# A change to a kernel

A Trainium2 kernel in raw Bass. Each change is traced through the code before it is run; then its result is given, and at the end why.

## The inputs

From the reference program:

~~~python
D_MODEL = 1024
BATCH = 1
SEQ = 1024
DEPTH = 1
DEC_BATCH = 1
DEC_SEQ = 64
PAST_LEN = 128
CHUNK = 64
SB_HEADS = 8
SB_HEAD_DIM = 128
SB_WIDTH = SB_HEADS * SB_HEAD_DIM
Q_BLOCK = 128
HG_HEADS = 8
HG_KEY_DIM = 128
HG_VAL_DIM = 128
HG_KEY_WIDTH = HG_HEADS * HG_KEY_DIM
HG_VAL_WIDTH = HG_HEADS * HG_VAL_DIM
HG_BLOCK = CHUNK // 4
LB_FLOOR = 1e-30
N_EXPERTS = 64
TOP_K = 8
N_GROUPS = 8
TOPK_GROUPS = 4
D_EXPERT = 256
D_SHARED = 256
ROUTE_SCALE = 2.5
EXPERT_BLOCK = 128
NEG_BIG = -1e9
ALPHA = (2 * DEPTH) ** 0.25
BETA = (8 * DEPTH) ** -0.25
LN_EPS = 1e-5
RMS_EPS = 1e-6
IN_SPLITS = (SB_WIDTH, SB_WIDTH, SB_WIDTH, HG_KEY_WIDTH, HG_KEY_WIDTH, HG_VAL_WIDTH, HG_VAL_WIDTH, D_MODEL, D_MODEL)
IN_WIDTH = sum(IN_SPLITS)
kernel_name = "stickbreak_hgrn2_moe_deepnorm_stream"
F32 = jnp.float32
_drawn_inputs = setup_inputs
def setup_inputs(seed: int = 0) -> dict:
    key = jax.random.key(seed)
    ks = jax.random.split(key, 24)
    def nrm(k, shape, scale):
        return jax.random.normal(k, shape, F32) * scale
    col_scale = jnp.asarray(np.concatenate(
        [np.full((s,), BETA if i in (2, 5) else 1.0, np.float32) for i, s in enumerate(IN_SPLITS)]))
    return {
        "x_prompt": nrm(ks[0], (BATCH, SEQ, D_MODEL), 1.0),
        "x_sample": nrm(ks[1], (DEC_BATCH, DEC_SEQ, D_MODEL), 1.0),
        "cache_sb_k": nrm(ks[2], (DEPTH, DEC_BATCH, PAST_LEN, SB_HEADS, SB_HEAD_DIM), 1.0),
        "cache_sb_v": nrm(ks[3], (DEPTH, DEC_BATCH, PAST_LEN, SB_HEADS, SB_HEAD_DIM), BETA),
        "state_hgrn": nrm(ks[4], (DEPTH, DEC_BATCH, HG_HEADS, HG_KEY_DIM, HG_VAL_DIM), 0.5),
        "ln_in_g": 1.0 + nrm(ks[5], (D_MODEL,), 0.02),
        "ln_in_b": nrm(ks[6], (D_MODEL,), 0.02),
        "w_in": nrm(ks[7], (DEPTH, D_MODEL, IN_WIDTH), D_MODEL ** -0.5) * col_scale,
        "w_out": nrm(ks[8], (DEPTH, SB_WIDTH, D_MODEL), SB_WIDTH ** -0.5 * BETA),
        "hg_norm": 1.0 + nrm(ks[9], (DEPTH, HG_VAL_DIM), 0.02),
        "hg_lb_logits": nrm(ks[10], (DEPTH, HG_KEY_WIDTH), 0.1),
        "ln1_g": 1.0 + nrm(ks[11], (DEPTH, D_MODEL), 0.02),
        "ln1_b": nrm(ks[12], (DEPTH, D_MODEL), 0.02),
        "w_router": nrm(ks[13], (DEPTH, D_MODEL, N_EXPERTS), D_MODEL ** -0.5),
        "router_bias": nrm(ks[14], (DEPTH, N_EXPERTS), 0.01),
        "w_exp_gate": nrm(ks[15], (DEPTH, N_EXPERTS, D_MODEL, D_EXPERT), D_MODEL ** -0.5),
        "w_exp_up": nrm(ks[16], (DEPTH, N_EXPERTS, D_MODEL, D_EXPERT), D_MODEL ** -0.5),
        "w_exp_down": nrm(ks[17], (DEPTH, N_EXPERTS, D_EXPERT, D_MODEL), D_EXPERT ** -0.5 * BETA),
        "w_sh_gate": nrm(ks[18], (DEPTH, D_MODEL, D_SHARED), D_MODEL ** -0.5),
        "w_sh_up": nrm(ks[19], (DEPTH, D_MODEL, D_SHARED), D_MODEL ** -0.5),
        "w_sh_down": nrm(ks[20], (DEPTH, D_SHARED, D_MODEL), D_SHARED ** -0.5 * BETA),
        "ln2_g": 1.0 + nrm(ks[21], (DEPTH, D_MODEL), 0.02),
        "ln2_b": nrm(ks[22], (DEPTH, D_MODEL), 0.02),
    }
def setup_inputs(seed=0):
    import zlib
    import numpy as np
    out = dict(_drawn_inputs(seed))
    spreads = {}
    factors = {'cache_sb_k': 3.578, 'state_hgrn': 8.0, 'hg_norm': 3.02, 'ln2_g': 2.749, 'ln2_b': 2.828}
    for name, (base, spread) in spreads.items():
        noise = np.random.default_rng([zlib.crc32(name.encode()), seed]).standard_normal(out[name].shape)
        drawn = base * np.exp(spread * noise) if base else spread * noise
        out[name] = __import__('jax').numpy.asarray(drawn.astype(out[name].dtype))
    for name, factor in factors.items():
        out[name] = (out[name] * factor).astype(out[name].dtype)
    return out
~~~

## The kernel

This version passes the check below. Parts that the changes do not touch are left out, as marked.

~~~python
from contextlib import ExitStack
import concourse.bass as bass
import numpy as np
from concourse import mybir
F32 = mybir.dt.float32
I32 = mybir.dt.int32
U32 = mybir.dt.uint32
F32R = mybir.dt.float32r
ACT = mybir.ActivationFunctionType
ALU = mybir.AluOpType
AX = mybir.AxisListType
P = 128
D = 1024
KT = D // P
SEQ, DEC, PAST = 1024, 64, 128
T = SEQ + DEC
NT = (T + P - 1) // P
HEADS = 8
NE, NGRP, TOPG, TOPK = 64, 8, 4, 8
EPG = NE // NGRP
FE = 256
ROUTE_SCALE = 2.5
NEG_BIG = -1e9
ALPHA = 2.0 ** 0.25
LN_EPS, RMS_EPS = 1e-5, 1e-6
LB_FLOOR = 1e-30
SCALE = P ** -0.5
# ... lines 28 to 33 stand in the diff
RANK_CAPS = [(4, 192), (10, 176), (28, 160), (40, 152), (50, 144), (NE, 128)]
PLACE_CAP = [next(cap for end, cap in RANK_CAPS if r < end) for r in range(NE)]
LEAST = min(PLACE_CAP)
OVB = max(min(n * -(-(T - LEAST) // P), (T * TOPK - n * (LEAST + 1)) // P + n) for n in range(1, NE + 1)
          if n * (LEAST + 1) <= T * TOPK)
SLOTS = NE * CAP + OVB * P
# ... lines 40 to 42 left out
(C_SQ, C_SK, C_SV, C_HQ, C_HF, C_HI, C_HG, C_GS, C_GH) = range(0, 9 * D, D)
def rows(t):
    return P if t < NT - 1 else T - P * (NT - 1)
def absolute(dve, out, x):
    return dve.scalar_tensor_tensor(out=out, in0=x, scalar=-1.0, in1=x, op0=ALU.mult, op1=ALU.max)
class Chain:
    def __init__(self, eng, sem):
        self.eng, self.sem, self.n = eng, sem, 0
    def __call__(self, ins):
        self.n += 1
        ins.then_inc(self.sem, 1)
        self.eng.wait_ge(self.sem, self.n)
class Phase:
    def __init__(self, nc, names, software_dma=()):
        self.nc, self.stack = nc, ExitStack()
        self.sems = [self.stack.enter_context(nc.semaphore(n)) for n in names.split()]
        self.queued = [self.sems[names.split().index(n)] for n in software_dma]
    def __enter__(self):
        self.block_ctx = self.nc.Block()
        return self.block_ctx.__enter__(), self.sems
    def __exit__(self, *a):
        self.block_ctx.__exit__(*a)
        self.nc.all_engine_barrier()
        for s in self.queued:
            self.nc.gpsimd.dma_reset(range(s.num, s.num + 1))
            self.nc.gpsimd.sem_clear(s)
        numbers = sorted(s.num for s in self.sems)
        starts = [n for n in numbers if n - 1 not in numbers]
        for n in starts:
            self.nc.sync.sem_clear(range(n, min(k for k in range(n, 257) if k not in numbers)))
        self.nc.all_engine_barrier()
        self.stack.close()
# ... lines 75 to 91 left out
def build(nc, a, o):
    ctx = ExitStack()
    with ctx:
        def sb(name, shape, dt=F32):
            return ctx.enter_context(nc.sbuf_tensor(name, shape, dt))
        def dram(name, shape, dt=F32):
            return nc.dram_tensor(name, shape, dt, kind="Internal").ap()
        xn_d = dram("xn_d", [NT * P, D])
        h2_d = dram("h2_d", [T, D])
        mT_d = dram("mT_d", [P, HEADS, T])
        ps = ctx.enter_context(nc.psum_tensor("ps", [P, 8, 512], F32))
        ident = sb("ident", [P, P])
        ones = sb("ones", [P, P])
        st = sb("st", [P, 2, 20])
        before = sb("before", [P, P])
        place, order = sb("place", [P, NE]), sb("order", [P, NE], I32)
        tok_d = dram("tok_d", [SLOTS, 2], U32)
        plan_d = dram("plan_d", [OVB + 1, 1], I32)
        gates_d = dram("gates_d", [T, NE])
        only_d = dram("only_d", [OVB, NE])
        ys_d = dram("ys_d", [T, D])
        dest_d = dram("dest_d", [P, NT, TOPK], U32)
# ... lines 114 to 120 stand in the diff
            xT = [msb(name, [P, KT, T], F32R) for name in ("xTh", "xTl")]
            woh, wol = (x[:, :, 0:D] for x in xT)
            with ExitStack() as c2:
                trir = c2.enter_context(nc.sbuf_tensor("trir", [P, 2, P], F32R))
                cap = c2.enter_context(nc.sbuf_tensor("cap", [P, P], F32))
                masks = c2.enter_context(nc.sbuf_tensor("masks", [P, NL + 1, P], F32))
                lbc = c2.enter_context(nc.sbuf_tensor("lbc", [P, 4, HEADS], F32))
# ... lines 128 to 139 stand in the diff
def constants(nc, ident, ones, before):
    with Phase(nc, "set_up") as (block, (set_up,)):
        @block.gpsimd
        def _(pool):
            pool.memset(ident[:, :], 0.0).then_inc(set_up, 1)
# ... lines 145 to 149 left out
            pool.affine_select(out=ident[:, :], in_=ident[:, :], compare_op=ALU.not_equal, fill=1.0, base=0,
                               pattern=[[-1, P]], channel_multiplier=1).then_inc(set_up, 1)
            pool.wait_ge(set_up, 5)
class Weights:
    def __init__(self, nc, name):
        self.nc, self.name = nc, name
    def __enter__(self):
        self.stack = ExitStack()
        self.raw = self.stack.enter_context(self.nc.sbuf_tensor(self.name + "_raw", [P, 2, KT, P], F32))
# ... lines 159 to 230 left out
def mixer(nc, a, o, xn_d, st, xT, woh, wol, ps, ident, ones, before, trir, cap, masks, lbc, small, mT_d):
# ... lines 232 to 241 left out
    with ExitStack() as c:
        def sb(name, shape, dt=F32):
            return c.enter_context(nc.sbuf_tensor(name, shape, dt))
        w = c.enter_context(Weights(nc, "w_mix"))
        qT, kT, rT, bT, kh, tmp, lsa, hg, gh, gs, oT, osbT = (
# ... lines 247 to 257 left out
        with ExitStack() as entry_only:
            xr = entry_only.enter_context(nc.sbuf_tensor("xr_m", [P, 4, D], F32))
            g_in, b_in = (entry_only.enter_context(nc.sbuf_tensor(n + "_m", [P, D], F32)) for n in ("g_in", "b_in"))
# ... lines 261 to 264 left out
        with Phase(nc, "arrived0 arrived1 rounded split mm_done act_read dve_read hn_in ck_in cv_in s_in v_out k_out s_out m_out "
# ... lines 266 to 276 left out
            arrived = (arrived0, arrived1)
            x_in, x_out = (xr0, xr1, xr2, xr3), (xs0, xs1, xs2, xs3)
# ... lines 279 to 320 left out
            def _(sp):
                def load(g):
                    kind, h = S.groups[g]
                    if g >= 2:
                        sp.wait_ge(split, g - 1)
                    c0 = COLUMNS[kind] + h * P
                    sp.dma_start(w.raw[:, g % 2, :, :], a["w_in"][0].rearrange("(k p) n -> p k n", p=P)[:, :, c0:c0 + P]) \
                        .then_inc(arrived[g % 2], 16)
# ... lines 329 to 412 left out
            def _(pe):
# ... lines 414 to 446 left out
                def attention(h):
# ... lines 448 to 464 left out
                    def shape(n):
# ... lines 466 to 589 left out
            def _(act):
# ... lines 591 to 628 left out
                def attention(h):
                    u0 = NU * h
                    def shape(n):
# ... lines 632 to 776 left out
            def _(dve):
# ... lines 778 to 815 left out
                def attention(h):
                    u0 = NU * h
                    def shape(n):
# ... lines 819 to 1039 left out
            def _(pool):
# ... lines 1041 to 1160 left out
                assert n == CONSTANTS
                for i in range(*S.pre):
                    split_due(i)
                for h in range(HEADS):
# ... lines 1165 to 1171 stand in the diff
            return c.enter_context(nc.sbuf_tensor(name, shape, dt))
        mT = sb("mTo", [P, 2, HEADS, P])
        mh, ml = (sb(n, [P, 2, HEADS, P], F32R) for n in ("mTh", "mTl"))
        gcol, bcol = sb("gcol1", [P, D]), sb("bcol1", [P, D])
        y = sb("y1", [P, 2, D])
        xT = sb("h2T", [P, KT, T])
        wr, rb = sb("wr", [P, KT, NE]), sb("rb", [P, NE])
        wg, wu, wd = sb("swg", [P, KT, FE]), sb("swu", [P, KT, FE]), sb("swd", [P, 2, D])
        hT, sl, ys = sb("shT", [P, 2, T]), sb("ssl", [P, 2, 368]), sb("ys", [P, 2, D])
        gates, chosen = sb("gates", [P, NT, NE]), sb("chosen", [P, NT, NE])
        picks = sb("picks", [P, NT, TOPK], U32)
# ... lines 1183 to 1191 left out
        pairs = sb("pairs", [P, NT, TOPK, 2], U32)
        dest = sb("dest", [P, NT, TOPK], U32)
        num = sb("num", [P, 4, NE])
# ... lines 1195 to 1197 left out
        hot, prod = sb("hot", [P, TOPK, NE]), sb("prod_", [P, TOPK, NE])
        pf, df = sb("pf", [P, TOPK]), sb("df", [P, TOPK])
# ... lines 1200 to 1202 left out
        tie, key, more, fewer, room, limit = (hot[:, k, :] for k in range(6))
        OB, TB, RB, POS, G, U = (0, 1), 2, 4, 5, 6, 7
        NUM, BASE, STEP, _ = (num[:, k, :] for k in range(4))
        gu = [(f, ci) for ci in range(3) for f in range(2)]
# ... lines 1207 to 1218 stand in the diff
            def _(sp):
                def m_load(t):
                    m = rows(t)
                    if t >= 2:
                        sp.wait_ge(m_low, t - 1)
                    sp.dma_start(mT[:, t % 2, :, 0:m], mT_d[:, :, t * P:t * P + m]).then_inc(m_in[t % 2], 16)
                def x_load(t):
                    m = rows(t)
                    if t >= 2:
                        sp.wait_ge(stored[t % 2], 16 * (t // 2))
                        sp.wait_ge(t_done, t - 1)
                    sp.dma_start(y[:m, t % 2, :], xn_d[t * P:t * P + m, :]).then_inc(x_in[t % 2], 16)
# ... lines 1231 to 1238 left out
                sp.wait_ge(pooled, 4)
                sp.dma_start(tok_d.rearrange("(p n) o -> p (n o)", p=P), fill[:, :]).then_inc(filled, 16)
                for dst, n in ((wg, "w_sh_gate"), (wu, "w_sh_up"), (wd, "w_sh_down")):
                    sp.dma_start(dst[:, :, :], a[n][0].rearrange("(k p) n -> p k n", p=P)).then_inc(w_in, 16)
                for t in range(NT):
                    m = rows(t)
                    if t + 2 < NT:
                        m_load(t + 2)
                    sp.wait_ge(y_ready, t + 1)
# ... lines 1248 to 1253 stand in the diff
                sp.dma_start(picks_d[:, :, :], picks[:, :, :]).then_inc(kept, 16)
# ... lines 1255 to 1267 stand in the diff
            def _(pe):
                def project(t, b):
                    m = rows(t)
                    if b == 0:
# ... lines 1272 to 1277 left out
                    mm.then_inc(mm_done, 1)
                def turn(t):
                    m = rows(t)
                    pe.wait_ge(y_ready, t + 1)
# ... lines 1282 to 1285 left out
                    mm.then_inc(t_done, 1)
                def scores(t):
# ... lines 1288 to 1291 left out
                    if t:
                        pe.wait_ge(s_done, t)
# ... lines 1294 to 1375 left out
                counts()
                gate_up(5)
                shared(5)
# ... lines 1379 to 1384 stand in the diff
                def sums(t):
                    m = rows(t)
                    stt = st[:m, t % 2, :]
                    dve.wait_ge(x_in[t % 2], 16 * (t // 2 + 1))
                    for b in range(2):
                        half = y[:m, t % 2, cols(b)]
                        dve.wait_ge(mm_done, 2 * t + b + 1)
# ... lines 1392 to 1485 left out
                def blocks():
                    dve.wait_ge(ordered, 1)
# ... lines 1488 to 1497 left out
                    ch(dve.tensor_tensor(cnt[:, 0, :], ps[:, RB, 0:NE], room[:, :], ALU.subtract))
                    for k in range(-(-(T - LEAST) // P)):
# ... lines 1500 to 1507 left out
                    ch(dve.tensor_scalar(STEP, cnt[:, 1, :], float(P), float(NE * CAP), ALU.mult, ALU.add))
                    ch(dve.tensor_tensor(STEP, STEP, limit[:, :], ALU.subtract))
                    ch(dve.tensor_scalar(cnt[:, 0, :], cnt[:, 3, :], rowf[:, 0:1], None, ALU.is_le))
                    ch(dve.tensor_reduce(planf[:, 0:1], cnt[:, 0, :], AX.X, ALU.add))
                    ch(dve.tensor_scalar(planf[:, 0:1], planf[:, 0:1], float(NE - 1), None, ALU.min))
# ... lines 1513 to 1518 stand in the diff
                ch(dve.tensor_copy(NUM, numi[:, :]))
                ch(dve.tensor_copy(rowf[:, 0:1], rowi[:, :]))
                ch(dve.tensor_scalar(BASE, NUM, float(CAP), None, ALU.mult))
# ... lines 1522 to 1539 left out
                route(NT - 1)
                slots(NT - 2)
                hidden(4)
                slots(NT - 1)
# ... lines 1544 to 1549 stand in the diff
                    m = rows(t)
                    act.wait_ge(t_done, t + 1)
                    for b in range(2):
                        act.activation(xT[:, 4 * b:4 * b + 4, t * P:t * P + m],
# ... lines 1554 to 1558 left out
                def sigmoid(t):
# ... lines 1560 to 1563 left out
                    act.activation(s[:m, t % 2, :], ps[:m, RB, 0:NE], ACT.Sigmoid).then_inc(s_done, 1)
                def silu(n):
                    f, ci = gu[n]
                    c0, cw = CHUNKS[ci]
                    act.wait_ge(g_done, n + 1)
                    if n >= 2:
                        act.wait_ge(h_done, n - 1)
                    act.activation(sl[:, n % 2, 0:cw], ps[:, G, 0:cw], ACT.Silu).then_inc(sl_done, 1)
                def rows_out(t):
                    m = rows(t)
                    act.wait_ge(d_done, 2 * t + 1)
                    if t >= 2:
                        act.wait_ge(y_out[t % 2], 16 * (t // 2))
# ... lines 1577 to 1615 left out
                    rows_out(t)
                    store(t)
                silu(4)
                silu(5)
# ... lines 1620 to 1627 stand in the diff
                    m = rows(t)
                    tile = [x[:, t % 2, :, 0:m] for x in (mT, mh, ml)]
                    pool.wait_ge(m_high, t + 1)
                    split_low(pool, tile[2], tile[0], tile[1]).then_inc(m_low, 1)
                def shift(t):
                    m = rows(t)
                    pool.wait_ge(scaled, t + 1)
                    pool.tensor_tensor(y[:m, t % 2, :], y[:m, t % 2, :], bcol[:m, :], ALU.add).then_inc(y_ready, 1)
                def send(t):
                    m = rows(t)
                    pool.wait_ge(dest_done, t + 1)
                    if t == 0:
                        pool.wait_ge(filled, 16)
                    for k in range(TOPK):
                        pool.indirect_dma_start(out=tok_d[:, :], out_offset=bass.IndirectOffsetOnAxis(ap=dest[:m, t, k:k + 1], axis=0),
                                                in_=pairs[:m, t, k, :], in_offset=None, bounds_check=last_slot,
                                                oob_is_err=False).then_inc(sent, 16)
                last_slot = pool.to_reg(SLOTS - 1)
                pool.memset(fill[:, :], NOBODY).then_inc(pooled, 1)
                pool.iota(tokens[:, :], pattern=[[P, NT]], base=0, channel_multiplier=1).then_inc(pooled, 1)
                pool.iota(numi[:, :], pattern=[[1, NE]], base=0, channel_multiplier=0).then_inc(pooled, 1)
                pool.iota(rowi[:, :], pattern=[[0, 1]], base=0, channel_multiplier=1).then_inc(pooled, 1)
                pool.wait_ge(m_low, 1)
                low(1)
                for x in (picks[:, NT - 1, :], dest[:, NT - 1, :], pairs[:, NT - 1, :, :]):
                    pool.memset(x, 0).then_inc(pooled, 1)
                pool.memset(earlier[:, :, :], 1.0).then_inc(pooled, 1)
                pool.wait_ge(pooled, 8)
                pool.affine_select(out=earlier[:, :, :], in_=earlier[:, :, :], compare_op=ALU.is_ge, fill=0.0, base=-1,
                                   pattern=[[1, NGRP], [-1, NGRP]], channel_multiplier=0).then_inc(pooled, 1)
                pool.wait_ge(par_in, 32)
                for t in range(NT):
                    if t >= 1 and t + 1 < NT:
                        low(t + 1)
                    shift(t)
                    if t >= 4:
# ... lines 1664 to 1671 stand in the diff
    tiles = [1 + (n > 0) for n in second]
# ... lines 1673 to 1687 stand in the diff
        xhl = sb("xghl", [P, KT, 2 * CAP], F32R)
# ... lines 1689 to 1701 stand in the diff
                x = a[n][0, bass.ds(e, 1)]
# ... lines 1703 to 1709 stand in the diff
            def low_part(dve, which, e):
                raw, hi, lo = ((wg, wgh, wgl), (wu, wuh, wul), (wd, wdh, wdl))[which]
                dve.wait_ge(high[which], e + 1)
                split_low(dve, lo[:, :, :], raw[:, e % 2, :, :], hi[:, :, :]).then_inc(low[which], 1)
            def transposed(e):
                cap, c2 = PLACE_CAP[e], second[e]
                out = [(xhl[:, :, 0:P], xhl[:, :, cap:cap + P], ps[:, TB:TB + 2, :].rearrange("p b (k n) -> p (b k) n", n=P))]
                if c2:
                    out.append((xhl[:, :, P:cap], xhl[:, :, cap + P:2 * cap],
                                ps[:, TB + 2, 0:KT * c2].rearrange("p (k n) -> p k n", n=c2)))
                return out
            def hidden_parts(e, first, at):
                b, c2 = e % 2, second[e]
                src = hT[:, 0:2 * PLACE_CAP[e]].rearrange("p (f n) -> p f n", f=2)
                out = [(first[:, b, :, :], src[:, :, 0:P])]
                if c2:
                    out.append((h2[:, b, :, at:at + c2], src[:, :, P:]))
                return out
            def row_tiles(e):
                return ((0, P), (1, second[e]))[:tiles[e]]
# ... lines 1730 to 1736 stand in the diff
                        expert[e] = sp.value_load(order[0:1, e:e + 1], min_val=0, max_val=NE - 1)
                    weights = source(names[which], expert[e])
                    if which == DOWN:
                        sp.dma_start(raw[:, e % 2, :, :], weights).then_inc(arrived[e % 2], 16)
# ... lines 1741 to 1751 stand in the diff
                            sp.wait_ge(low[which], e + 1)
                            load(which, e + 2)
# ... lines 1754 to 1773 stand in the diff
                                                oob_is_err=False).then_inc(x_in[b], 16)
                def add(e):
                    b = e % 2
                    pool.wait_ge(y_ready, 2 * upto[e + 1])
                    if second[e]:
                        pool.wait_ge(y_merged, 2 * doubles[e + 1])
                    if e:
                        pool.wait_ge(stored[1 - b], 16 * of_buffer[1 - b][e])
# ... lines 1782 to 1789 stand in the diff
                    add(e)
                for b in range(2):
                    pool.wait_ge(stored[b], 16 * of_buffer[b][NE])
            @block.tensor
            def _(pe):
                def turn(e):
                    b, c2 = e % 2, second[e]
                    pe.wait_ge(x_in[b], 16 * of_buffer[b][e + 1])
                    if e:
                        pe.wait_ge(x_low, upto[e])
                    for k in range(KT):
                        mm = pe.transpose(ps[:, TB + k // 4, k % 4 * P:(k % 4 + 1) * P], xg[:, b, 0, k * P:(k + 1) * P], ident[:, :])
                    if c2:
                        for k in range(KT):
                            mm = pe.transpose(ps[:, TB + 2, k * c2:(k + 1) * c2], xg[:c2, b, 1, k * P:(k + 1) * P], ident[:c2, :c2])
                    mm.then_inc(t_done, 1)
                def gate_up(e):
                    cap = PLACE_CAP[e]
                    pe.wait_ge(x_low, upto[e + 1])
                    for which, wh, wl, bank, done in ((GATE, wgh, wgl, GB, g_done), (UP, wuh, wul, UB, u_done)):
                        pe.wait_ge(low[which], e + 1)
                        for f in range(2):
                            if bank + f:
                                wait_copied(e - 2, DB.index(bank + f))
                            elif e:
                                pe.wait_ge(gu_sum, 2 * e)
# ... lines 1816 to 1822 left out
                def wait_copied(e, n):
                    if e >= 0:
                        pe.wait_ge(y_ready, 2 * upto[e] + min(n + 1, 2 * tiles[e]))
                        if n >= 2 and second[e]:
                            pe.wait_ge(y_merged, 2 * doubles[e] + n - 1)
                def down(e, following):
                    b, cap = e % 2, PLACE_CAP[e]
                    pe.wait_ge(low[DOWN], e + 1)
                    pe.wait_ge(h_done, upto[e + 1])
                    for n in range(2 * tiles[e]):
                        j, q = divmod(n, 2)
                        m = second[e]
                        if following and n in (1, 2):
                            pe.wait_ge(gu_sum, 2 * e + n + 2)
                        if e and n == 0:
                            wait_copied(e - 1, 0)
                        for f in range(2):
                            high_w, low_w = (x[:, f, q * 512:(q + 1) * 512] for x in (wdh, wdl))
                            if j:
                                both = h2[:, b, f, 0:LOW + m]
                                pe.matmul(ps[:LOW + m, DB[n], :], both, low_w, start=f == 0, stop=False)
                                mm = pe.matmul(ps[:LOW + m, DB[n], :], both, high_w, start=False, stop=f == 1)
# ... lines 1845 to 1856 stand in the diff
                    if e + 1 < NE:
                        turn(e + 1)
                    if e:
                        down(e - 1, True)
                down(NE - 1, False)
            @block.scalar
            def _(act):
                def x_high_part(e):
                    act.wait_ge(t_done, e + 1)
                    for hi, _, src in transposed(e):
                        split_high(act, hi, src).then_inc(x_high, 1)
                def hidden_high(e):
                    act.wait_ge(h_s, e + 1)
                    if e >= 2:
                        act.wait_ge(d_done, 2 * upto[e - 1])
                    for part, src in hidden_parts(e, hh, 0):
                        split_high(act, part, src).then_inc(h_high, 1)
                def copy_rows(e):
                    b = e % 2
                    act.activation(wcol[:, b, :], tabw[:, e:e + 1, :].rearrange("p a j -> p (a j)"), ACT.Copy).then_inc(w_ready, 1)
                    act.wait_ge(w_ready, e + 1)
                    for n in range(2 * tiles[e]):
                        j, q = divmod(n, 2)
                        m = (P, second[e])[j]
                        act.wait_ge(d_done, 2 * upto[e] + n + 1)
                        if n == 0 and e >= 2:
                            act.wait_ge(stored[b], 16 * of_buffer[b][e])
# ... lines 1884 to 1890 stand in the diff
                for e in range(NE):
                    cap = PLACE_CAP[e]
                    if e:
                        high_part(act, DOWN, e - 1)
                    if e + 1 < NE:
                        high_part(act, GATE, e + 1)
                    act.wait_ge(u_done, e + 1)
                    if e:
                        act.wait_ge(h_s, e)
                    act.activation(up[:, 0:2 * cap].rearrange("p (f n) -> p f n", f=2), ps[:, UB:UB + 2, cap:2 * cap],
                                   ACT.Copy).then_inc(u_part, 1)
                    act.wait_ge(gu_sum, 2 * e + 1)
                    act.activation(sl[:, 0:2 * cap], gate[:, 0:2 * cap], ACT.Silu).then_inc(s_done, 1)
# ... lines 1904 to 1910 left out
                high_part(act, DOWN, NE - 1)
                copy_rows(NE - 1)
            @block.vector
            def _(dve):
                def x_low_part(e):
                    for n, (hi, lo, src) in enumerate(transposed(e)):
                        dve.wait_ge(x_high, upto[e] + n + 1)
                        split_low(dve, lo, src, hi).then_inc(x_low, 1)
                def merge(e):
                    b, c2 = e % 2, second[e]
                    if not c2:
                        return
                    for q in range(2):
                        dve.wait_ge(y_ready, 2 * upto[e] + 3 + q)
# ... lines 1925 to 1941 stand in the diff
                for e in range(NE):
                    cap = PLACE_CAP[e]
                    if e >= 2:
                        merge(e - 2)
                    if e:
                        low_part(dve, DOWN, e - 1)
                    dve.wait_ge(g_done, e + 1)
                    if e:
                        dve.wait_ge(s_done, e)
                    gate_of, up_of = (x[:, 0:2 * cap].rearrange("p (f n) -> p f n", f=2) for x in (gate, up))
                    dve.tensor_copy(gate_of, ps[:, GB:GB + 2, cap:2 * cap]).then_inc(gu_part, 1)
                    dve.wait_ge(gu_part, e + 1)
                    dve.tensor_tensor(gate_of, gate_of, ps[:, GB:GB + 2, 0:cap], ALU.add).then_inc(gu_sum, 1)
                    if e + 1 < NE:
                        low_part(dve, GATE, e + 1)
                    dve.wait_ge(u_part, e + 1)
                    dve.tensor_tensor(up_of, up_of, ps[:, UB:UB + 2, 0:cap], ALU.add).then_inc(gu_sum, 1)
                    dve.wait_ge(gu_sum, 2 * e + 2)
                    dve.wait_ge(s_done, e + 1)
                    if e:
                        dve.wait_ge(h_high, upto[e])
                    dve.tensor_tensor(hT[:, 0:2 * cap], sl[:, 0:2 * cap], up[:, 0:2 * cap], ALU.mult).then_inc(h_s, 1)
                    if e + 1 < NE:
                        x_low_part(e + 1)
                    dve.wait_ge(h_high, upto[e + 1])
                    for (lo, src), (hi, _) in zip(hidden_parts(e, hl, LOW), hidden_parts(e, hh, 0)):
                        split_low(dve, lo, src, hi).then_inc(h_done, 1)
# ... lines 1969 to 1973 left out
def late_slots(nc, tok_d, dest_d, picks_d, pairs_d, step_d, limit_d):
    with ExitStack() as c:
        def sb(name, shape, dt=F32):
            return c.enter_context(nc.sbuf_tensor(name, shape, dt))
        dest, picks = sb("ldest", [P, NT, TOPK], U32), sb("lpicks", [P, NT, TOPK], U32)
        pairs, step = sb("lpairs", [P, NT, TOPK, 2], U32), sb("lstep", [P, NE])
        numi, num, limit = sb("lnumi", [P, NE], I32), sb("lnum", [P, NE]), sb("llimit", [P, NE])
        lim = sb("llim", [P, NT * TOPK])
        pf, df, before = (sb(n, [P, NT * TOPK]) for n in ("lpf", "ldf", "lbefore"))
        hot, prod = sb("lhot", [P, TOPK, NE]), sb("lprod", [P, TOPK, NE])
        with Phase(nc, "lin numbered ldve placed lout", ("lout",)) as (block, (lin, numbered, ldve, placed, lout)):
# ... lines 1985 to 2021 left out
            def _(pool):
# ... lines 2023 to 2025 left out
                for t in range(NT):
                    m = rows(t)
                    for k in range(TOPK):
                        pool.indirect_dma_start(out=tok_d[:, :], out_offset=bass.IndirectOffsetOnAxis(ap=dest[:m, t, k:k + 1], axis=0),
                                                in_=pairs[:m, t, k, :], in_offset=None, bounds_check=last_slot,
                                                oob_is_err=False).then_inc(lout, 16)
                pool.wait_ge(lout, 16 * NT * TOPK)
def overflow(nc, a, ps, ident, h2_d, ys_d, tok_d, plan_d, gates_d, only_d, dest_d, picks_d, pairs_d, step_d, limit_d, bufs):
    wg, wu, wd, xg, sl, yo = bufs
    with ExitStack() as c:
# ... lines 2036 to 2043 left out
        with nc.Fori(0, OVB) as i:
            with nc.If(i < total):
                with Phase(nc, "oin ocl ox ot ocp ogu os oh od osc oy oout", ("ox", "oout")) as (block, (
# ... lines 2047 to 2058 left out
                    def _(pool):
# ... lines 2060 to 2064 left out
                        pool.indirect_dma_start(out=gr[:, :], out_offset=None, in_=gates_d[:, :], in_offset=at,
                                                bounds_check=T - 1, oob_is_err=False).then_inc(ox, 16)
                        pool.indirect_dma_start(out=yo[:, 0, 0, :], out_offset=None, in_=ys_d[:, :], in_offset=at,
                                                bounds_check=T - 1, oob_is_err=False).then_inc(ox, 16)
                        pool.indirect_dma_start(out=xg[:, 0, 0, :], out_offset=None, in_=h2_d[:, :],
                                                in_offset=at, bounds_check=T - 1, oob_is_err=False).then_inc(ox, 16)
                        pool.wait_ge(oy, 2)
                        pool.indirect_dma_start(out=ys_d[:, :], out_offset=at, in_=yo[:, 0, 0, :], in_offset=None,
                                                bounds_check=T - 1, oob_is_err=False).then_inc(oout, 16)
# ... lines 2074 to 2114 left out
def combine(nc, a, o, ys_d, h2_d):
    with ExitStack() as c:
# ... lines 2117 to 2122 left out
        with Phase(nc, "par_in x_in0 x_in1 x_in2 x_in3 x_in4 x_in5 x_in6 x_in7 x_in8 eps_set summed centre spread_ready root_ready inverted "
# ... lines 2124 to 2126 left out
            x_in = (x_in0, x_in1, x_in2, x_in3, x_in4, x_in5, x_in6, x_in7, x_in8)
# ... lines 2128 to 2202 left out
~~~

## The check

Each version is built for the chip and then run in the instruction-level simulator with its race detector on. The run must end, and the outputs must be finite and agree with the reference within bounds. A version can fail by a data race, a semaphore race, a deadlock, NaN or inf, wrong values, a read of memory that it has not written, or a refusal by the build. The simulator fills memory that was never written with NaN and refuses most reads of bytes that still belong to an earlier tile. The race detector takes semaphore waits and drains, with what follows from them, as order. Queue order serves between TensorE's matmuls and transposes, except in the row-tile case below; on another engine it does not order a compute instruction's write after an earlier compute instruction's read, whatever the distance. It also counts as data races, when nothing orders them, two engines on one PSUM bank and 32-partition quadrant, reads included; two matmuls from different row tiles of one tiling mode into one bank and quadrant; and two Pool instructions in which different Q7 cores both read or both write the same 16 partitions, the cores being counted from each operand's start partition. A wait on an engine's compute instruction covers its earlier compute instructions. Most reads of SBUF or PSUM bytes last written under another tensor's name are refused, padding included.

## Change 1, to the kernel above

~~~diff
--- before.py
+++ after.py
@@ -28,6 +28,7 @@
 LN_SHIFT = 50
 LN2 = float(np.log(2.0))
 CAP = 192
+LOW = 64
 LATE = 1 << 16
 NOBODY = 4 * T
 STATIC = 2
@@ -114,7 +115,15 @@
         picks_d = dram("picks_d", [P, NT, TOPK], U32)
         pairs_d = dram("pairs_d", [P, NT * TOPK * 2], U32)
         step_d, limit_d = dram("step_d", [P, NE]), dram("limit_d", [P, NE])
+        kept, yo0, yo1, xi0, xi1 = (ctx.enter_context(nc.semaphore(n)) for n in ("kept", "yo0", "yo1", "xi0", "xi1"))
+        def first_experts(stack, suffix):
+            return [stack.enter_context(nc.sbuf_tensor(n + suffix, shape, dt)) for n, shape, dt in (
+                ("wg", [P, 2, KT, FE], F32), ("wu", [P, 2, KT, FE], F32), ("wd", [P, 2, 2, D], F32), ("xg", [P, 2, 2, D], F32),
+                ("tab", [P, NE, 2], U32), ("tabw", [P, NE, 2], F32), ("tb", [NE, CAP, 2], U32), ("tbf", [NE, CAP], F32),
+                ("twice", [NE, 2, LOW], F32))]
         constants(nc, ident, ones, before)
+        with ExitStack() as c2:
+            early = first_experts(c2, "_early")
         with ExitStack() as mix_ctx:
             def msb(name, shape, dt=F32):
                 return mix_ctx.enter_context(nc.sbuf_tensor(name, shape, dt))
@@ -128,12 +137,15 @@
                 small = c2.enter_context(nc.sbuf_tensor("small", [P, 2], F32))
                 mixer(nc, a, o, xn_d, st, xT, woh, wol, ps, ident, ones, before, trir, cap, masks, lbc, small, mT_d)
             bridge(nc, a, ps, ident, ones, before, st, woh, wol, mT_d, xn_d, h2_d, ys_d, tok_d, plan_d, gates_d, only_d, dest_d,
-                   picks_d, pairs_d, step_d, limit_d, place, order)
+                   picks_d, pairs_d, step_d, limit_d, place, order, early, kept, (yo0, yo1), (xi0, xi1))
         with ExitStack() as c2:
-            bufs = [c2.enter_context(nc.sbuf_tensor(n, shape, F32)) for n, shape in (
-                ("wg", [P, 2, KT, FE]), ("wu", [P, 2, KT, FE]), ("wd", [P, 2, 2, D]), ("xg", [P, 2, 2, D]),
+            first_experts(c2, "_reserved")
+            wg, wu, wd, xg, tab, tabw = early[:6]
+            bufs = [wg, wu, wd, xg] + [c2.enter_context(nc.sbuf_tensor(n, shape, F32)) for n, shape in (
                 ("sl", [P, 2 * CAP]), ("yo", [P, 2, 2, D]))]
-            experts(nc, a, ps, ident, tok_d, h2_d, ys_d, place, order, bufs)
+            experts(nc, a, ps, ident, h2_d, ys_d, order, tab, tabw, bufs, kept, (yo0, yo1), (xi0, xi1))
+            for sem in (kept, yo0, yo1, xi0, xi1):
+                nc.sync.sem_clear(range(sem.num, sem.num + 1))
             overflow(nc, a, ps, ident, h2_d, ys_d, tok_d, plan_d, gates_d, only_d, dest_d, picks_d, pairs_d, step_d, limit_d,
                      bufs)
         combine(nc, a, o, ys_d, h2_d)
@@ -1165,7 +1177,8 @@
                     attention(h)
                     hgrn(h)
 def bridge(nc, a, ps, ident, ones, before, st, woh, wol, mT_d, xn_d, h2_d, ys_d, tok_d, plan_d, gates_d, only_d, dest_d, picks_d,
-           pairs_d, step_d, limit_d, place, order):
+           pairs_d, step_d, limit_d, place, order, early, kept, y_out, x_early):
+    ewg, ewu, ewd, exg, tab, tabw, tb, tbf, twice = early
     FILL = SLOTS // P
     with ExitStack() as c:
         def sb(name, shape, dt=F32):
@@ -1207,12 +1220,13 @@
         down = [(t, b) for t in range(NT) for b in range(2)]
         with Phase(nc, "r_in par_in m_in0 m_in1 x_in0 x_in1 m_high m_low mm_done sum_done dve_s var_ready root_ready scaled y_ready "
                        "stored0 stored1 t_done h_copied r_done s_done chosen_done routed pos_done slot_read dest_done sent filled "
-                       "w_in g_done u_done sl_done h_done d_done y_left y_right yo0 yo1 pooled cnt_done ranked ordered planned kept") as (
+                       "w_in g_done u_done sl_done h_done d_done y_left y_right pooled cnt_done ranked ordered planned "
+                       "x_clear early_in tb_in tb_f tbT_done tab_s") as (
                 block, (r_in, par_in, m_in0, m_in1, x_in0, x_in1, m_high, m_low, mm_done, sum_done, dve_s, var_ready, root_ready,
                         scaled, y_ready, stored0, stored1, t_done, h_copied, r_done, s_done, chosen_done, routed, pos_done, slot_read,
-                        dest_done, sent, filled, w_in, g_done, u_done, sl_done, h_done, d_done, y_left, y_right, yo0, yo1, pooled,
-                        cnt_done, ranked, ordered, planned, kept)):
-            x_in, m_in, stored, y_out = (x_in0, x_in1), (m_in0, m_in1), (stored0, stored1), (yo0, yo1)
+                        dest_done, sent, filled, w_in, g_done, u_done, sl_done, h_done, d_done, y_left, y_right, pooled,
+                        cnt_done, ranked, ordered, planned, x_clear, early_in, tb_in, tb_f, tbT_done, tab_s)):
+            x_in, m_in, stored = (x_in0, x_in1), (m_in0, m_in1), (stored0, stored1)
             def cols(b):
                 return slice(b * 512, (b + 1) * 512)
             @block.sync
@@ -1248,6 +1262,11 @@
                     sp.dma_start(h2_d[t * P:t * P + m, :], y[:m, t % 2, :]).then_inc(stored[t % 2], 16)
                     if t + 2 < NT:
                         x_load(t + 2)
+                sp.wait_ge(mm_done, 2 * NT)
+                for e in range(STATIC):
+                    for raw, n in ((ewg, "w_exp_gate"), (ewu, "w_exp_up")):
+                        sp.dma_start(raw[:, e, :, :], a[n][0, e]).then_inc(early_in, 16)
+                    sp.dma_start(ewd[:, e, :, :], a["w_exp_down"][0, e].rearrange("(k p) n -> p k n", p=P)).then_inc(early_in, 16)
                 sp.wait_ge(routed, NT)
                 sp.dma_start(gates_d[0:SEQ, :].rearrange("(t p) e -> p t e", p=P), gates[:, 0:NT - 1, :]).then_inc(kept, 16)
                 sp.dma_start(gates_d[SEQ:T, :], gates[:DEC, NT - 1, :]).then_inc(kept, 16)
@@ -1255,13 +1274,16 @@
                 sp.wait_ge(dest_done, NT)
                 sp.dma_start(dest_d[:, :, :], dest[:, :, :]).then_inc(kept, 16)
                 sp.dma_start(pairs_d[:, :], pairs[:, :, :, :].rearrange("p t k o -> p (t k o)")).then_inc(kept, 16)
+                sp.wait_ge(sent, 16 * NT * TOPK)
+                sp.dma_start(tb[:, :, :].rearrange("e s o -> e (s o)"), tok_d[0:NE * CAP, :].rearrange("(e s) o -> e (s o)", e=NE)) \
+                    .then_inc(tb_in, 16)
                 sp.wait_ge(planned, 1)
                 sp.dma_start(plan_d[0:OVB, :], plan[0:OVB, 0:1]).then_inc(kept, 16)
                 sp.dma_start(plan_d[OVB:OVB + 1, :], plan[0:1, 1:2]).then_inc(kept, 16)
                 sp.dma_start(only_d[:, :], only[0:OVB, :]).then_inc(kept, 16)
                 sp.dma_start(step_d[:, :], STEP).then_inc(kept, 16)
                 sp.dma_start(limit_d[:, :], limit[:, :]).then_inc(kept, 16)
-                sp.wait_ge(kept, 16 * 10)
+                sp.wait_ge(early_in, 16 * 3 * STATIC)
                 sp.wait_ge(stored[0], 16 * 5)
                 sp.wait_ge(stored[1], 16 * 4)
             @block.tensor
@@ -1379,6 +1401,11 @@
                 order_out()
                 for t in range(6, NT):
                     shared(t)
+                pe.wait_ge(tb_f, 2)
+                pe.wait_ge(planned, 1)
+                for n, lhs in enumerate((tbf[:, 0:P], tb[:, 0:P, 1].bitcast(F32), tbf[:, P:], twice[:, :, :].rearrange("e o s -> e (o s)"))):
+                    mm = pe.matmul(ps[:lhs.shape[-1], RB, n * NE:(n + 1) * NE], lhs, place[:NE, :], start=True, stop=True)
+                mm.then_inc(tbT_done, 1)
             @block.vector
             def _(dve):
                 ch = Chain(dve, dve_s)
@@ -1513,6 +1540,14 @@
                     ch(dve.tensor_copy(planf[:, 1:2], cnt[:, 3, NE - 1:NE]))
                     ch(dve.tensor_copy(plan[:, :], planf[:, :]))
                     dve.tensor_scalar(only[:, :], NUM, planf[:, 0:1], None, ALU.is_equal).then_inc(planned, 1)
+                def tables():
+                    dve.wait_ge(tb_in, 16)
+                    dve.tensor_copy(twice[:, :, :], tb[:, P:P + LOW, 1].bitcast(F32).unsqueeze(1).to_broadcast([NE, 2, LOW])).then_inc(tb_f, 1)
+                    dve.tensor_copy(tbf[:, :], tb[:, :, 0]).then_inc(tb_f, 1)
+                    dve.wait_ge(tbT_done, 1)
+                    for j, m in ((0, P), (1, CAP - P)):
+                        dve.tensor_copy(tab[:m, :, j], ps[:m, RB, 2 * j * NE:(2 * j + 1) * NE]).then_inc(tab_s, 1)
+                        dve.tensor_copy(tabw[:, :, j], ps[:, RB, (2 * j + 1) * NE:(2 * j + 2) * NE]).then_inc(tab_s, 1)
                 dve.wait_ge(m_high, 1)
                 split_low(dve, ml[:, 0, :, :], mT[:, 0, :, :], mh[:, 0, :, :]).then_inc(m_low, 1)
                 dve.wait_ge(pooled, 4)
@@ -1544,6 +1579,7 @@
                 ranks()
                 hidden(5)
                 blocks()
+                tables()
             @block.scalar
             def _(act):
                 def evacuate(t):
@@ -1620,8 +1656,6 @@
                 for t in range(5, NT):
                     rows_out(t)
                     store(t)
-                act.wait_ge(y_out[0], 16 * 5)
-                act.wait_ge(y_out[1], 16 * 4)
             @block.gpsimd
             def _(pool):
                 def low(t):
@@ -1664,8 +1698,19 @@
                         send(t - 4)
                 for t in range(NT - 4, NT):
                     send(t)
-                pool.wait_ge(sent, 16 * NT * TOPK)
-def experts(nc, a, ps, ident, tok_d, h2_d, ys_d, place, order, bufs):
+                pool.wait_ge(stored[0], 16 * 5)
+                pool.wait_ge(stored[1], 16 * 4)
+                last_token = pool.to_reg(T - 1)
+                pool.wait_ge(mm_done, 2 * NT)
+                pool.memset(exg[:, :, :, :], 0.0).then_inc(x_clear, 1)
+                pool.wait_ge(x_clear, 1)
+                pool.wait_ge(tab_s, 4)
+                for e in range(STATIC):
+                    for j, m in ((0, P), (1, PLACE_CAP[e] - P)):
+                        pool.indirect_dma_start(out=exg[:m, e, j, :], out_offset=None, in_=h2_d[:, :],
+                                                in_offset=bass.IndirectOffsetOnAxis(ap=tab[:m, e, j:j + 1], axis=0),
+                                                bounds_check=last_token, oob_is_err=False).then_inc(x_early[e], 16)
+def experts(nc, a, ps, ident, h2_d, ys_d, order, tab, tabw, bufs, kept, y_out, x_in):
     wg, wu, wd, xg, sl, yo = bufs
     C2 = max(PLACE_CAP) - P
     second = [cap - P for cap in PLACE_CAP]
@@ -1673,15 +1718,11 @@
     upto = [sum(tiles[:e]) for e in range(NE + 1)]
     of_buffer = [[sum(tiles[r] for r in range(b, e, 2)) for e in range(NE + 1)] for b in range(2)]
     doubles = [upto[e] - e for e in range(NE + 1)]
-    LOW = 64
     GB, UB, TB, DB = 0, 2, 5, (4, 1, 2, 3)
     LIST = 4
     with ExitStack() as c:
         def sb(name, shape, dt=F32):
             return c.enter_context(nc.sbuf_tensor(name, shape, dt))
-        tab = sb("tab", [P, NE, 2], U32)
-        tabw = sb("tabw", [P, NE, 2])
-        tb, tbf, twice = sb("tb", [NE, CAP, 2], U32), sb("tbf", [NE, CAP]), sb("twice", [NE, 2, LOW])
         wcol = sb("wcol", [P, 2, 2])
         wgh, wgl, wuh, wul = (sb(n, [P, KT, FE], F32R) for n in ("wgh", "wgl", "wuh", "wul"))
         wdh, wdl = (sb(n, [P, 2, D], F32R) for n in ("wdh", "wdl"))
@@ -1689,13 +1730,13 @@
         gate, up = sb("gate", [P, 2 * CAP]), sb("up", [P, 2 * CAP])
         hT = sb("hT", [P, 2 * CAP])
         hh, hl, h2 = (sb(n, [P, 2, 2, P], F32R) for n in ("hTh", "hTl", "hT2"))
-        with Phase(nc, "cleared gu_part gu_sum g_in0 g_in1 u_in0 u_in1 d_in0 d_in1 x_in0 x_in1 t_done x_high x_low gh gl uh ul dh dl "
-                       "g_done u_done s_done h_s h_high h_done d_done y_ready w_ready st0 st1 tb_in tb_f tbT_done tab_s u_part "
+        with Phase(nc, "gu_part gu_sum g_in0 g_in1 u_in0 u_in1 d_in0 d_in1 t_done x_high x_low gh gl uh ul dh dl "
+                       "g_done u_done s_done h_s h_high h_done d_done y_ready w_ready st0 st1 h2_clear u_part "
                        "y_merged") as (block, (
-                cleared, gu_part, gu_sum, gi0, gi1, ui0, ui1, di0, di1, xi0, xi1, t_done, x_high, x_low, gh, gl, uh, ul, dh, dl,
-                g_done, u_done, s_done, h_s, h_high, h_done, d_done, y_ready, w_ready, st0, st1, tb_in, tb_f, tbT_done,
-                tab_s, u_part, y_merged)):
-            g_in, u_in, d_in, x_in, stored = (gi0, gi1), (ui0, ui1), (di0, di1), (xi0, xi1), (st0, st1)
+                gu_part, gu_sum, gi0, gi1, ui0, ui1, di0, di1, t_done, x_high, x_low, gh, gl, uh, ul, dh, dl,
+                g_done, u_done, s_done, h_s, h_high, h_done, d_done, y_ready, w_ready, st0, st1, h2_clear,
+                u_part, y_merged)):
+            g_in, u_in, d_in, stored = (gi0, gi1), (ui0, ui1), (di0, di1), (st0, st1)
             high, low = (gh, uh, dh), (gl, ul, dl)
             GATE, UP, DOWN = range(3)
             def source(n, e):
@@ -1703,7 +1744,8 @@
                 return x.rearrange("o p k n -> p (o k) n") if len(a[n].shape) == 5 else x.rearrange("o (k p) n -> p (o k) n", p=P)
             def high_part(act, which, e):
                 arrived, raw, hi = ((g_in, wg, wgh), (u_in, wu, wuh), (d_in, wd, wdh))[which]
-                act.wait_ge(arrived[e % 2], (16 if which == DOWN else 32) * (e // 2 + 1))
+                if e >= STATIC:
+                    act.wait_ge(arrived[e % 2], (16 if which == DOWN else 32) * (e // 2))
                 if e:
                     act.wait_ge(*((d_done, 2 * upto[e]) if which == DOWN else ((g_done, u_done)[which], e)))
                 split_high(act, hi[:, :, :], raw[:, e % 2, :, :]).then_inc(high[which], 1)
@@ -1730,7 +1772,6 @@
             @block.sync
             def _(sp):
                 names = ("w_exp_gate", "w_exp_up", "w_exp_down")
-                expert = {e: e for e in range(STATIC)}
                 def load(which, e):
                     arrived, raw = ((g_in, wg), (u_in, wu), (d_in, wd))[which]
                     if e not in expert:
@@ -1741,11 +1782,7 @@
                     else:
                         for k in (slice(0, KT // 2), slice(KT // 2, KT)):
                             sp.dma_start(raw[:, e % 2, k, :], weights[:, k, :]).then_inc(arrived[e % 2], 16)
-                sp.dma_start(tb[:, :, :].rearrange("e s o -> e (s o)"), tok_d[0:NE * CAP, :].rearrange("(e s) o -> e (s o)", e=NE)) \
-                    .then_inc(tb_in, 16)
-                for e in range(2):
-                    for which in range(3):
-                        load(which, e)
+                expert = {}
                 for e in range(NE):
                     if e + 2 < NE:
                         for which in (GATE, UP):
@@ -1754,20 +1791,16 @@
                     if 1 <= e < NE - 1:
                         sp.wait_ge(low[DOWN], e)
                         load(DOWN, e + 1)
+                sp.wait_ge(kept, 16 * 10)
             @block.gpsimd
             def _(pool):
-                pool.memset(xg[:, 0, :, :], 0.0).then_inc(cleared, 1)
-                pool.memset(xg[:, 1, :, :], 0.0).then_inc(cleared, 1)
-                pool.wait_ge(cleared, 2)
                 last_row = pool.to_reg(T - 1)
-                pool.wait_ge(tab_s, 6)
                 def rows_of(e, j, m):
                     return bass.IndirectOffsetOnAxis(ap=tab[:m, e, j:j + 1], axis=0)
                 def gather(e):
                     b = e % 2
-                    if e >= 2:
-                        pool.wait_ge(x_in[b], 16 * of_buffer[b][e])
-                        pool.wait_ge(t_done, e - 1)
+                    pool.wait_ge(x_in[b], 16 * of_buffer[b][e])
+                    pool.wait_ge(t_done, e - 1)
                     for j, m in row_tiles(e):
                         pool.indirect_dma_start(out=xg[:m, b, j, :], out_offset=None, in_=h2_d[:, :],
                                                 in_offset=rows_of(e, j, m), bounds_check=last_row,
@@ -1782,8 +1815,11 @@
                     for j, m in row_tiles(e):
                         pool.indirect_dma_start(out=ys_d[:, :], out_offset=rows_of(e, j, m), in_=yo[:m, b, j, :], in_offset=None,
                                                 compute_op=ALU.add, bounds_check=last_row, oob_is_err=False).then_inc(stored[b], 16)
-                for e in range(NE):
+                for e in range(STATIC, NE):
                     gather(e)
+                    if e == 3:
+                        pool.wait_ge(y_out[0], 16 * 5)
+                        pool.wait_ge(y_out[1], 16 * 4)
                     if e >= 3:
                         add(e - 3)
                 for e in range(NE - 3, NE):
@@ -1845,12 +1881,6 @@
                             else:
                                 mm = split_product(pe, ps[:, DB[n], :], hh[:, b, f, :], hl[:, b, f, :], high_w, low_w, f == 0, f == 1)
                         mm.then_inc(d_done, 1)
-                pe.wait_ge(tb_f, 2)
-                weights = tb[:, :, 1].bitcast(F32)
-                for n, lhs in enumerate((tbf[:, 0:P], weights[:, 0:P], tbf[:, P:P + C2],
-                                         twice[:, :, :].rearrange("e o s -> e (o s)"))):
-                    mm = pe.matmul(ps[:C2 if n == 2 else P, LIST, n * NE:(n + 1) * NE], lhs, place[:NE, :], start=True, stop=True)
-                mm.then_inc(tbT_done, 1)
                 turn(0)
                 for e in range(NE):
                     gate_up(e)
@@ -1884,7 +1914,7 @@
                         part = slice(LOW, LOW + m) if j else slice(0, P)
                         act.activation(yo[:m, b, j, q * 512:(q + 1) * 512], ps[part, DB[n], :], ACT.Copy,
                                        scale=wcol[part, b, j:j + 1]).then_inc(y_ready, 1)
-                act.wait_ge(tab_s, 6)
+                act.wait_ge(h2_clear, 1)
                 high_part(act, GATE, 0)
                 x_high_part(0)
                 high_part(act, UP, 0)
@@ -1925,17 +1955,7 @@
                         out = yo[:c2, b, 1, q * 512:(q + 1) * 512]
                         dve.scalar_tensor_tensor(out=out, in0=ps[:c2, DB[2 + q], :], scalar=wcol[:c2, b, 1:2], in1=out, op0=ALU.mult,
                                                  op1=ALU.add).then_inc(y_merged, 1)
-                dve.memset(h2[:, :, :, :].bitcast(F32), 0.0).then_inc(tab_s, 1)
-                dve.memset(tabw[:, :, :], 0.0).then_inc(tab_s, 1)
-                dve.wait_ge(tab_s, 2)
-                dve.wait_ge(tb_in, 16)
-                dve.tensor_copy(twice[:, :, :], tb[:, P:P + LOW, 1].bitcast(F32).unsqueeze(1).to_broadcast([NE, 2, LOW])).then_inc(tb_f, 1)
-                dve.tensor_copy(tbf[:, :], tb[:, :, 0]).then_inc(tb_f, 1)
-                dve.wait_ge(tbT_done, 1)
-                for j, m in ((0, P), (1, C2)):
-                    tokT, wT = ps[:m, LIST, 2 * j * NE:(2 * j + 1) * NE], ps[:, LIST, (2 * j + 1) * NE:(2 * j + 2) * NE]
-                    dve.tensor_copy(tab[:m, :, j], tokT).then_inc(tab_s, 1)
-                    dve.tensor_copy(tabw[:, :, j], wT).then_inc(tab_s, 1)
+                dve.memset(h2[:, :, :, :].bitcast(F32), 0.0).then_inc(h2_clear, 1)
                 low_part(dve, GATE, 0)
                 x_low_part(0)
                 low_part(dve, UP, 0)
~~~

### Trace

1. Hunks in order.
   - `LOW = 64` becomes global.
   - `build` makes global semaphores `kept, yo0, yo1, xi0, xi1`. It allocates and releases `*_early`, later allocates `*_reserved`, and clears the five semaphores after `experts`.
   - `bridge` drops `yo0 yo1 kept` from its phase and adds `x_clear early_in tb_in tb_f tbT_done tab_s`.
   - SP in bridge: loads of experts 0 and 1, the `tb` load, and no final `kept` wait.
   - PE and DVE in bridge: the four list matmuls in bank `RB`, and `tables()`.
   - ACT loses its final `y_out` waits. Pool clears `exg` and gathers for e = 0, 1.
   - `experts` loses that work. `high_part`, `gather`, the load loop and the `h2` clear change, and the `kept` and `y_out` waits arrive.

2. Where do the early buffers lie? Per partition: wg, wu, wd, xg at 16384 each = 65536; tab and tabw 512 each; tb 1536; tbf 768; twice 512. The total is 69376 bytes. They are released before `mix_ctx`, so `xTh` and `xTl`, 8*1088*4 = 34816 each (69632), take the same start. Early fits under xT with 256 bytes spare. In bridge the xT bytes serve only as `woh, wol`. `*_reserved` repeats the shapes in order from the same stack point, so nothing in `experts` lands on them.

3. Is xT still being read when early is written? `project` ends with `mm.then_inc(mm_done, 1)`, two per tile, 18 in all. SP has `sp.wait_ge(mm_done, 2 * NT)` before the weight loads, and `tb` follows on the same sequencer. Pool has the same wait before the memset. DVE writes twice/tbf after `tb_in`, and tab/tabw after `tbT_done`. All follow the last projection.

4. Names and coverage. ewg, ewu and ewd are filled for e = 0, 1, which is both slots; exg is fully memset. tab column 0 gets 128 rows and column 1 gets 64 (`CAP - P`), while gathers read at most `PLACE_CAP[e] - P` = 64. tabw gets all 128 partitions in both columns, so its removed memset had nothing left to supply. `experts` uses these same early handles, so no bytes are read under the reserved name.

5. Shapes of the static loads. `a[n][0, e]` goes to `[P, KT, FE]`, which needs gate and up as five-dimensional arrays. `source` has a branch `len(a[n].shape) == 5` giving exactly p k n. The declaration of `a` is left out. That branch is consistent with prepacked gate/up, and down uses the `(k p)` form. This stays a small uncertainty.

6. `tb` against the sends. Pool issues 9*8 = 72 sends, each adding 16. SP waits `sent` >= 1152, the full total, before reading `tok_d`; by the Trainium skill's DMA page only the full count means landed data. Pool's first send waited for `filled`, so the fill is ordered too. That same SP wait replaces the removed Pool wait for the lifetime of `dest` and `pairs`.

7. List matmuls. The outputs are 128, 128, 64 and 128 partitions by 64 columns, 256 columns of bank 4, inside 512. Each is a complete start/stop group, so the bit clearing described on the skill's PSUM page destroys no open sum. PE waits `planned`, after DVE's reads of `RB` in `blocks`; ACT's sigmoid reads precede `route`. `place` comes from the ranking ahead of `planned`. DVE reads only after `tbT_done`, PE's last instruction in the phase. The bank choice inside `shared` is left out; the printed constants set RB apart from OB and TB.

8. Deadlock? Pool sends do not depend on `tb`. SP goes sent → tb load → `planned`. DVE finishes `blocks`, then waits `tb_in`. PE finishes `shared` and `order_out`, then waits `tb_f` = 2. DVE gives four `tab_s` increments; Pool waits 4. The `stored` waits of Pool (80 and 64) depend on SP's earlier loop. There is no cycle.

9. Suspicion: SP no longer waits `kept` in bridge, so DMAs may still read `gates, picks, dest, pairs, plan, only, STEP, limit` while `experts` overwrites them. Sizes decide. From the xT end, bridge places mTo, mTh, mTl 24576; gcol, bcol 8192; y 8192; h2T 34816; wr, rb 2304; swg, swu, swd 24576; shT 8704; ssl 2944, so `ys` starts at 114304 and `gates` at 122496. Relative to the early start these are 183936 and 192128. The other kept sources are declared later, with `num` and `hot` among them.
   `experts` uses 69376 + sl 1536 + yo 16384 + wcol 16 + four weights 32768 + wdh/wdl 16384 + xghl 12288 + gate/up 3072 + hT 1536 + three hidden 6144 = 159504. That ends about 24,400 bytes below `ys`. Neither the kept reads nor the in-flight stores from `ys` are overwritten there. `overflow` allocates only after SP's `sp.wait_ge(kept, 16 * 10)`, and Pool's `y_out` waits come inside `experts` as well.

10. `ys_d`: shared rows must land before accumulation. At e = 3 Pool waits `y_out[0]` 80 and `y_out[1]` 64 (five even and four odd tiles), then calls `add(0)`. This is the first touch of `ys_d` in `experts`.

11. xi counts. Experts 0 and 1 have cap 192, so two gathers each: xi0 = 32, xi1 = 32. `turn(0)` waits 16*of_buffer[0][1] = 32. `gather(2)` waits xi0 >= 32 and `t_done` >= 1. A middle trip, e = 20: the buffer-0 total of earlier even ranks, then `t_done` 19. Last, `turn(63)` waits the full xi1 total, and `turn(62)` took xi0's. The gathers read `h2_d` after both `stored` totals, and exg's memset is closed by `x_clear`.

12. Weight counts. For e = 0, 1 `high_part` skips the wait; SP waited `early_in` 96 = 16*3*2 before bridge's barrier. For e = 2 gate waits 32*1 and down 16*1. Gate/up 2 load after `low` >= 1; down 2 loads at loop trip e = 1 after `low[DOWN]` >= 1. At e = 63 gate needs 32*31, and 31 odd loads exist. `expert = {}` makes each rank from 2 read its order.

13. `h2` memset lost its DVE self-wait. ACT waits `h2_clear` before everything; DVE's later h2 write waits `h_high`, produced by ACT after that. PE waits `h_done`. The chain orders all three, and `tabw` is covered by the barrier.

14. Semaphore clears. Phase exit clears only its own numbers, so the xi, yo and kept increments survive. The five global clears follow the `experts` exit barrier, when final increments have been waited by PE, Pool and SP. Removed names `place`, `tok_d`, `tb`, `cleared` have no printed use left in `experts`.

15. Weighing: no fault is found on the printed lines. The riskiest access is the kept and `ys` DMA reads crossing into `experts`; the closing fact is its extent, about 159,500 against 183936, with `sp.wait_ge(kept, 16 * 10)` before reuse. The remaining doubt is the left-out layout of the expert weights and the bank use in `shared`. The forecast is a pass.

Verdict before the run: it passes the check (chance of passing: 83 in 100).

### Result

The version passed the check.

## Why change 1 passed

A near version read memory that it had not written, or went out of bounds:

~~~text
RuntimeError: Attempt to read data for sbuf tensor wg (id: 115) accessed memory that's potentially conflicting with
  - wg_early (line 120, 
~~~

From that version to this one:

~~~diff
--- before.py
+++ after.py
@@ -140,5 +140,6 @@
                    picks_d, pairs_d, step_d, limit_d, place, order, early, kept, (yo0, yo1), (xi0, xi1))
         with ExitStack() as c2:
-            wg, wu, wd, xg, tab, tabw = first_experts(c2, "")[:6]
+            first_experts(c2, "_reserved")
+            wg, wu, wd, xg, tab, tabw = early[:6]
             bufs = [wg, wu, wd, xg] + [c2.enter_context(nc.sbuf_tensor(n, shape, F32)) for n, shape in (
                 ("sl", [P, 2 * CAP]), ("yo", [P, 2, 2, D]))]
@@ -1221,9 +1222,9 @@
                        "stored0 stored1 t_done h_copied r_done s_done chosen_done routed pos_done slot_read dest_done sent filled "
                        "w_in g_done u_done sl_done h_done d_done y_left y_right pooled cnt_done ranked ordered planned "
-                       "early_in tb_in tb_f tbT_done tab_s") as (
+                       "x_clear early_in tb_in tb_f tbT_done tab_s") as (
                 block, (r_in, par_in, m_in0, m_in1, x_in0, x_in1, m_high, m_low, mm_done, sum_done, dve_s, var_ready, root_ready,
                         scaled, y_ready, stored0, stored1, t_done, h_copied, r_done, s_done, chosen_done, routed, pos_done, slot_read,
                         dest_done, sent, filled, w_in, g_done, u_done, sl_done, h_done, d_done, y_left, y_right, pooled,
-                        cnt_done, ranked, ordered, planned, early_in, tb_in, tb_f, tbT_done, tab_s)):
+                        cnt_done, ranked, ordered, planned, x_clear, early_in, tb_in, tb_f, tbT_done, tab_s)):
             x_in, m_in, stored = (x_in0, x_in1), (m_in0, m_in1), (stored0, stored1)
             def cols(b):
@@ -1701,4 +1702,7 @@
                 pool.wait_ge(stored[1], 16 * 4)
                 last_token = pool.to_reg(T - 1)
+                pool.wait_ge(mm_done, 2 * NT)
+                pool.memset(exg[:, :, :, :], 0.0).then_inc(x_clear, 1)
+                pool.wait_ge(x_clear, 1)
                 pool.wait_ge(tab_s, 4)
                 for e in range(STATIC):
~~~

The place most easily broken is the hand-over of prefetched bytes between two phases. Bridge fills expert weights, `exg`, `tab` and `tabw` under the `_early` names; `experts` then reads them. The check refuses most reads of bytes last written under another tensor's name, so the handles of the prefetched weights and tables must be the same ones. `wg, wu, wd, xg, tab, tabw = early[:6]` does that, while `first_experts(c2, "_reserved")` only holds the address range so that `sl`, `yo` and the rest land above it.

The near version had `first_experts(c2, "")[:6]`, new tensors on the same bytes, and its message names exactly this: a read for `wg` conflicting with `wg_early`. The first reader is likely the split of expert 0's gate weights; the message does not name the instruction.

The step between the versions also adds `pool.memset(exg[:, :, :, :], 0.0)` after `pool.wait_ge(mm_done, 2 * NT)`, with `x_clear` before the gathers. It covers `exg` rows that a gather skips for an out-of-range token. No run shows the effect of this memset separately.

Reuse of the bytes of `xT` is ordered by the `mm_done` waits on SP and Pool.

On a chip. No chip run of this version is shown, and a pass in the simulator leaves that open.

The trace in hindsight. The forecast was right. Step 4, with step 2's layout, decided it: the early handles are written and read under one name. Step 9's relative offsets recount: 114304 + 69632 = 183936, and `experts` ends at about 159,500, a gap of about 24,400 bytes. Step 12's counts hold: odd experts 3 to 63 give 31 loads.

Step 5 rested on the left-out shape of the expert weights, step 7 on unprinted lines of `shared`, and step 9 on the assumed stack placement and left-out declarations; the pass settles these for the simulator only.

To carry over. When a prefetch moves into an earlier phase, check that the later phase reads through the very handles that were written, that a reservation keeps other tensors off those bytes, and that every byte a gather may skip holds finite data.
